# A change to a kernel

A Trainium2 kernel in raw Bass. Each change is traced through the code before it is run; then its result is given, and at the end why.

## The inputs

From the reference program:

~~~python
D_MODEL = 1024
BATCH = 1
SEQ = 1024
DEPTH = 2
CTX_LEN = 256
GRID_W = 64
N_MIXERS = 2
N_HEADS = 16
N_KV_HEADS = 4
HEAD_DIM = D_MODEL // N_HEADS
GROUP = N_HEADS // N_KV_HEADS
Q_WIDTH = N_HEADS * HEAD_DIM
KV_WIDTH = N_KV_HEADS * HEAD_DIM
WINDOW = 128
Q_BLOCK = 128
ROPE_BASE = 10000.0
AXIS_ROT = HEAD_DIM // 2
F_GROUPS = 4
N_EXPERTS = 64
TOP_K = 8
N_EXPERT_GROUPS = 8
TOPK_GROUPS = 4
EXPERT_FF = D_MODEL // 4
SHARED_FF = D_MODEL // 4
ROUTED_SCALE = 2.5
MOE_BLOCK = 128
N_ATTN_LAYERS = (DEPTH + N_MIXERS - 1) // N_MIXERS
N_FNET_LAYERS = DEPTH // N_MIXERS
DEEPNORM_ALPHA = (2.0 * DEPTH) ** 0.25
DEEPNORM_BETA = (8.0 * DEPTH) ** -0.25
LN_EPS = 1e-5
MOD_EPS = 1e-6
kernel_name = "hybrid_swa_fnet_moe_diffusion_trunk"
_drawn_inputs = setup_inputs
def setup_inputs(seed: int = 0) -> dict:
    key = jax.random.key(seed)
    ks = jax.random.split(key, 20)
    f32 = jnp.float32
    D = D_MODEL
    def nrm(k, shape, s):
        return jax.random.normal(k, shape, f32) * s
    qkv_col_scale = jnp.concatenate([jnp.ones((Q_WIDTH + KV_WIDTH,), f32),
                                     jnp.full((KV_WIDTH,), DEEPNORM_BETA, f32)])
    return {
        "x": nrm(ks[0], (BATCH, SEQ, D), 1.0),
        "c": nrm(ks[1], (BATCH, D), 1.0),
        "ctx": nrm(ks[2], (BATCH, CTX_LEN, D), 1.0),
        "c_ctx": nrm(ks[3], (D,), 1.0),
        "w_ada": nrm(ks[4], (DEPTH, D, 6 * D), D ** -0.5),
        "b_ada": nrm(ks[5], (DEPTH, 6 * D), 0.02),
        "ln_g": 1.0 + nrm(ks[6], (DEPTH, 2, D), 0.02),
        "ln_b": nrm(ks[7], (DEPTH, 2, D), 0.02),
        "attn_w_qkv": nrm(ks[8], (N_ATTN_LAYERS, D, Q_WIDTH + 2 * KV_WIDTH), D ** -0.5) * qkv_col_scale,
        "attn_w_o": nrm(ks[9], (N_ATTN_LAYERS, Q_WIDTH, D), Q_WIDTH ** -0.5 * DEEPNORM_BETA),
        "attn_sinks": nrm(ks[10], (N_ATTN_LAYERS, N_HEADS), 0.5),
        "fnet_w": nrm(ks[11], (N_FNET_LAYERS, D, D), D ** -0.5 * DEEPNORM_BETA),
        "router_w": nrm(ks[12], (DEPTH, D, N_EXPERTS), D ** -0.5),
        "router_bias": nrm(ks[13], (DEPTH, N_EXPERTS), 0.01),
        "exp_w_gate": nrm(ks[14], (DEPTH, N_EXPERTS, D, EXPERT_FF), D ** -0.5),
        "exp_w_up": nrm(ks[15], (DEPTH, N_EXPERTS, D, EXPERT_FF), D ** -0.5),
        "exp_w_down": nrm(ks[16], (DEPTH, N_EXPERTS, EXPERT_FF, D), EXPERT_FF ** -0.5 * DEEPNORM_BETA),
        "sh_w_gate": nrm(ks[17], (DEPTH, D, SHARED_FF), D ** -0.5),
        "sh_w_up": nrm(ks[18], (DEPTH, D, SHARED_FF), D ** -0.5),
        "sh_w_down": nrm(ks[19], (DEPTH, SHARED_FF, D), SHARED_FF ** -0.5 * DEEPNORM_BETA),
    }
def setup_inputs(seed=0):
    import zlib
    import numpy as np
    out = dict(_drawn_inputs(seed))
    spreads = {}
    factors = {'attn_sinks': 8.0}
    for name, (base, spread) in spreads.items():
        noise = np.random.default_rng([zlib.crc32(name.encode()), seed]).standard_normal(out[name].shape)
        drawn = base * np.exp(spread * noise) if base else spread * noise
        out[name] = __import__('jax').numpy.asarray(drawn.astype(out[name].dtype))
    for name, factor in factors.items():
        out[name] = (out[name] * factor).astype(out[name].dtype)
    return out
~~~

## The kernel

This version passes the check below. Parts that the changes do not touch are left out, as marked.

~~~python
from contextlib import ExitStack
import numpy as np
import concourse.bass as bass
from concourse import mybir
F32 = mybir.dt.float32
BF16 = mybir.dt.bfloat16
I32 = mybir.dt.int32
U32 = mybir.dt.uint32
ALU = mybir.AluOpType
ACT = mybir.ActivationFunctionType
AX = mybir.AxisListType.X
ds = bass.ds
P = 128
# ... lines 14 to 17 left out
NT = SEQ // P
CT = CTX // P
HEADS, KV_HEADS, HD = 16, 4, 64
# ... lines 21 to 53 left out
    def __init__(self, eng, sem, base=0):
        self.eng, self.sem, self.base, self.n = eng, sem, base, 0
# ... lines 56 to 75 left out
def at_least(eng, sem, value):
    if not isinstance(value, int) or value > 0:
        eng.wait_ge(sem, value)
# ... lines 79 to 84 left out
    first, last = {}, {}
# ... lines 86 to 112 left out
    before = np.where(p[:, None] <= p[None, :], 0, gone)
    after = np.where(p[None, :] <= p[:, None], 0, gone)
# ... lines 115 to 135 left out
        turns, _, last = schedule(l)
        small[:, 5 + l] = len(turns) + 1 + p
        small[0, 5 + l] = last[EXPERTS - RING] + 2
    for half in range(2):
# ... lines 140 to 157 left out
def trunk(nc, A, out):
# ... lines 159 to 166 left out
    with ExitStack() as whole:
        stages = []
        def pools(ctx):
            stages.append(None)
            tag = f"_{len(stages)}"
            def sb(name, shape, dt=F32):
                return ctx.enter_context(nc.sbuf_tensor(name + tag, shape, dt))
            def ps(name, shape, dt=F32):
                return ctx.enter_context(nc.psum_tensor(name + tag, shape, dt))
            def sem(name):
                made.append(nc.alloc_semaphore(name + tag))
                return made[-1]
# ... lines 179 to 184 left out
            return sb, ps, sem
        sb, _, sem = pools(whole)
        ident = sb("ident", [P, P])
# ... lines 188 to 194 left out
        scatter_sems = [[[sem(f"added_l{l}_{par}{half}") for half in range(2)] for par in range(2)] for l in range(DEPTH)]
# ... lines 196 to 202 left out
        def fetch_early(sp, layer):
            if layer == 0:
                sp.dma_start(mod[:, 0:2 * D], acc_dram[:, 0]).then_inc(early_sum_in, 16)
            else:
                for j, name in enumerate(("ln_g", "ln_b")):
                    sp.dma_start(mod[:, j * D:(j + 1) * D], A[name][layer, 1:2].to_broadcast([P, D])).then_inc(early_ln_in, 16)
        def load_sums(sp, layer, t, buf, slot):
            sp.dma_start(buf, y_dram[layer][2 * t * P:2 * (t + 1) * P].rearrange("(i q) d -> q i d", q=P)
                         ).then_inc(summed_in[layer][slot], 16)
# ... lines 212 to 257 left out
        def project_qkv(kT, v, modc, mask, sink):
# ... lines 259 to 264 left out
            with ExitStack() as ctx:
                sb, ps, sem = pools(ctx)
# ... lines 267 to 287 left out
                psT = ps("psT", [P, KT, P])
                psQ = ps("psQ", [P, 3, 512])
                psqT = ps("psqT", [P, KT, P])
                pskT = ps("pskT", [P, KV_HEADS, P])
# ... lines 292 to 310 left out
                bursts = {(s, half): 0 for s in range(N + 2) for half in range(2)}
# ... lines 312 to 322 left out
                with nc.Block(no_gpsimd_drain=True) as block:
                    @block.sync
                    def _(sp):
# ... lines 326 to 329 left out
                        def later_slice(n):
# ... lines 331 to 334 left out
                            elif j >= 3:
# ... lines 336 to 349 left out
                        sp.dma_start(ident[:], A["ident"]).then_inc(ident_in, 16)
# ... lines 351 to 361 left out
                        sp.dma_start(sink[:], A["attn_sinks"][0:1].to_broadcast([P, HEADS])).then_inc(first_in, 16)
# ... lines 363 to 365 left out
                        for s in range(2, N + 2):
                            for half in range(2):
                                for n in range(begin[s, half], begin[s, half] + bursts[s, half]):
# ... lines 369 to 386 left out
                    def _(dve):
# ... lines 388 to 394 left out
                        dve.tensor_copy(rows[:], silu[:].unsqueeze(3).to_broadcast([P, 2, KT, B])).then_inc(rows_done, 1)
# ... lines 396 to 416 left out
                        def rotate(s, t):
# ... lines 418 to 422 left out
                            cs = rope[:, t:t + 1, 0:HD].to_broadcast([P, n, HD])
                            sn = rope[:, t:t + 1, HD:2 * HD].rearrange("p a (x b c) -> p a x b c", b=2, c=HD // 4)
                            dve.tensor_tensor(t1.rearrange("p (h d) -> p h d", d=HD),
                                              qk[:].rearrange("p (h d) -> p h d", d=HD), cs, ALU.mult)
                            src = qk[:].rearrange("p (h x b c) -> p h x b c", x=2, b=2, c=HD // 4)
                            dst = t2.rearrange("p (h x b c) -> p h x b c", x=2, b=2, c=HD // 4)
                            for half in range(2):
                                for b in range(2):
                                    last = dve.tensor_tensor(dst[:, :, half, b, :], src[:, :, half, 1 - b, :],
                                                             sn[:, :, half, b, :].to_broadcast([P, n, HD // 4]), ALU.mult)
                            link(last)
                            dve.tensor_tensor(t1[:, 0:QW], t1[:, 0:QW], t2[:, 0:QW], ALU.add)
                            twice = lambda b: b[:, QW:].rearrange("p (h d) -> p h d", d=HD).unsqueeze(2).to_broadcast([P, KV_HEADS, 2, HD])
                            dve.tensor_tensor(kr[:], twice(t1), twice(t2), ALU.add).then_inc(rope_done, 1)
                        def add_slices(s, half):
                            for n in range(begin[s, half], begin[s, half] + bursts[s, half]):
                                l, q, k, h = place(n)
                                dve.wait_ge(later_in[n % len(later)], 16 * (n // len(later) + 1))
                                at_least(dve, acc_done, n - 1)
# ... lines 442 to 446 left out
                                else:
# ... lines 448 to 450 left out
                                    elif k == 0 and h == 0:
# ... lines 452 to 458 left out
                        for s in range(N + 2):
# ... lines 460 to 463 left out
                            elif s < N:
# ... lines 465 to 469 left out
                            if 0 <= s - 2 < N:
                                dve.wait_ge(T_done, s - 1)
                                slot = s - 2 + NT + 2 if s - 2 < CT else s - 2 - CT + 1
                                dve.tensor_copy(kT[:, :, slot * P:(slot + 1) * P], pskT[:]).then_inc(kT_done, 1)
                            if 0 <= s - 1 < CT:
                                dve.wait_ge(kv_done, s)
                                after(dve, T_done, s - 1, 1)
                                kk = qk[:, QW:].rearrange("p (h d) -> p h d", d=HD)
                                dve.tensor_copy(kr[:], kk.unsqueeze(2).to_broadcast([P, KV_HEADS, 2, HD])).then_inc(rope_done, 1)
                            elif CT <= s - 1 < N:
# ... lines 480 to 484 left out
                    def _(act):
# ... lines 486 to 488 left out
                        for n, i in enumerate((1, 0)):
                            act.activation(stage[:, i], acc[i], ACT.Copy).then_inc(staged, 1)
                        for n, to in enumerate((modc[:, 0:D], mod[:, 0:D])):
                            act.wait_ge(spread_mm, n + 1)
                            act.activation(to, flat2(psQ[:, 0:2]), ACT.Copy).then_inc(shift_done, 1)
                        def whole_rows(g):
                            act.wait_ge(sum_mm, g + 1)
                            act.activation(mod[:, (2 + g) * D:(3 + g) * D], psT[:].rearrange("p k c -> p (k c)"), ACT.Copy).then_inc(sum_done, 1)
                        for s in range(N + 2):
                            if 0 <= s - 1 < N:
                                is_ctx = s - 1 < CT
                                act.wait_ge(mm_done, s)
                                slot = s - 1 + NT + 2 if is_ctx else s - 1 - CT + 1
                                act.activation(v[:, slot], psQ[:, 2, KVW:], ACT.Copy)
                                after(act, rope_done, s - 1, 1)
                                act.activation(qk[:, QW:], psQ[:, 2, 0:KVW], ACT.Copy).then_inc(kv_done, 1)
                            if s < N:
                                act.wait_ge(uT_mm, s + 1)
                                after(act, mm_done, s, 1)
                                act.activation(uT[:], psT[:], ACT.Copy).then_inc(uT_done, 1)
                            if CT <= s - 1 < N:
                                act.activation(qk[:, 0:QW], psQ[:, 0:2].rearrange("p a b -> p (a b)"), ACT.Copy).then_inc(qk_done, 1)
                            if s >= N:
                                whole_rows(2 * (s - N))
                            if CT <= s - 2 < N:
                                t = s - 2 - CT
                                act.wait_ge(T_done, s - 1)
                                at_least(act, q_out, t * 16)
                                act.activation(qT[:], psqT[:], ACT.Copy).then_inc(qT_done, 1)
# ... lines 518 to 520 left out
                    def _(pe):
# ... lines 522 to 542 left out
                        def whole_rows(g):
# ... lines 544 to 546 left out
                            at_least(pe, sum_done, g)
# ... lines 548 to 552 left out
                        for s in range(N + 2):
# ... lines 554 to 571 left out
                            if s < N:
                                pe.wait_ge(u_done, s + 1)
                                after(pe, uT_done, s, 1)
                                for k in range(KT):
                                    last = pe.transpose(psT[:, k], u[:, k * P:(k + 1) * P], ident[:])
# ... lines 577 to 579 left out
                            if 0 <= s - 2 < N:
# ... lines 581 to 583 left out
                                if not is_ctx:
                                    after(pe, qT_done, s - 2 - CT, 1)
                                    for k in range(KT):
                                        pe.transpose(psqT[:, k], t1[:, k * P:(k + 1) * P], ident[:])
                                for h in range(KV_HEADS):
                                    last = pe.transpose(pskT[:, h], kr[:, h].rearrange("p a d -> p (a d)"), ident[:])
# ... lines 590 to 592 left out
        def attend(kT, v, w_o, oT, first_q, mask, sink):
            W = 3 * P
            S = W + CTX
            SC = HD ** -0.5
            H, KC, PAIRS = HEADS, S // P, HEADS // 2
            N = NT * PAIRS
            with ExitStack() as ctx:
                sb, ps, sem = pools(ctx)
                qT = first_q[:].rearrange("p (i k c) -> p i k c", i=2, k=KT)
                identb = sb("identb", [P, P], BF16)
                nsink = sb("nsink", [P, H])
                mx, nm = sb("mx", [P, 2, 2]), sb("nm", [P, H])
# ... lines 605 to 623 stand in the diff
                    return t, (2 * c + a) * 4 + 2 * half
                def near_tiles(t):
                    return range(max(0, t - 1), min(NT, t + 2))
                def width(p):
                    near = len(near_tiles(p // PAIRS)) * P
                    return near, near + CTX
                def slot(t, j):
                    near = near_tiles(t)
                    return near[j] + 1 if j < len(near) else NT + 2 + j - len(near)
# ... lines 633 to 635 left out
                with nc.Block(no_gpsimd_drain=True) as block:
                    @block.sync
                    def _(sp):
# ... lines 639 to 641 left out
                        for a in range(2):
                            for c in range(2):
                                first = (2 * c + a) * 4 * HD
                                sp.dma_start(w_o[a * HD:(a + 1) * HD, 4 * c:4 * c + 4],
                                             A["attn_w_o"][0, first:first + 4 * HD].rearrange("(i p) n -> p i n", p=HD)).then_inc(w_in, 16)
                        def clear(n):
                            if n == 0:
                                sp.dma_start(u_dram[DUMMY:, :].rearrange("p (h c) -> p h c", h=2),
                                             zero.unsqueeze(1).to_broadcast([P, 2, D // 2])).then_inc(zero_out, 16)
                                return
                            l, j, h = (n - 1) // 4, (n - 1) // 2 % 2, (n - 1) % 2
                            half = y_dram[l].rearrange("(n p j) (h c) -> j h p n c", p=P, j=2, h=2)
                            if j == 1:
                                sp.dma_start(half[1, h], zero.unsqueeze(1).to_broadcast([P, YROWS // P, D // 2])).then_inc(zero_out, 16)
                            else:
                                sp.dma_start(half[0, h, :, NT], zero).then_inc(zero_out, 16)
                        def share_of(n):
                            sp.wait_ge(den_lifted, n + 1)
                            at_least(sp, o_done, n)
                            sp.dma_start(den_dram, den_rows[:]).then_inc(rows_out, 16)
                            sp.wait_ge(rows_out, 16 * n + 16)
                            for a in range(2):
# ... lines 664 to 670 stand in the diff
                                load(t)
                            share_of(n)
                            if n < 1 + 4 * DEPTH:
                                clear(n)
                        sp.wait_ge(w_in, 64)
                        sp.wait_ge(zero_out, 16 + 64 * DEPTH)
# ... lines 677 to 682 stand in the diff
                        dve.tensor_scalar(nsink[:], sink[:], -1.0, None, ALU.mult).then_inc(set_up, 1)
                        dve.wait_ge(set_up, 2)
                        def largest(p, j):
                            dve.wait_ge(score_mm, p + 1)
                            at_least(dve, max_done, p - 1)
                            dve.tensor_reduce(mx[:, p % 2, j:j + 1], halves_of(p, pair[p % 2])[j], AX, ALU.max).then_inc(own, 1)
                        def shift(p):
                            t, h = heads(p)
                            dve.wait_ge(own, 2 * p + 2)
                            if p % 4 == 0:
                                at_least(dve, sink_in, p // 4 - 1)
                                at_least(dve, exp_done, 2 * (p - 4))
                            dve.scalar_tensor_tensor(out=nm[:, h:h + 2], in0=mx[:, p % 2], scalar=-SC, in1=nsink[:, h:h + 2],
                                                     op0=ALU.mult, op1=ALU.min).then_inc(max_done, 1)
                        def copy(p):
                            q = p // 2
                            dve.wait_ge(T_first, p + 1)
                            at_least(dve, pv_mm, 2 * q - 2)
                            two = pT[:, q % 2, p % 2 * 2:p % 2 * 2 + 2].rearrange("p s c -> p (s c)")
                            dve.tensor_copy(two[:, 0:512], pair[p % 2][:, 0:512]).then_inc(copied_d, 1)
                        def sinks(n):
                            c = n % 2
                            dve.wait_ge(max_done, 4 * n + 4)
                            at_least(dve, den_done, n)
                            dve.tensor_tensor(es[:], sink[:, 8 * c:8 * c + 8], nm[:, 8 * c:8 * c + 8], ALU.add).then_inc(sink_in, 1)
                        def denominators(n):
                            c = n % 2
                            dve.wait_ge(sink_done, n + 1)
                            dve.wait_ge(exp_done, 8 * n + 8)
                            at_least(dve, den_mm, n)
                            dve.tensor_tensor(es[:], rs[:, 8 * c:8 * c + 8], es[:], ALU.add).then_inc(den_own, 1)
                            dve.wait_ge(den_own, n + 1)
# ... lines 715 to 723 stand in the diff
                        for p in range(N + 2):
                            if p + 1 < N:
                                largest(p + 1, 0)
                            if p < N:
                                copy(p)
                            if p + 1 < N:
                                largest(p + 1, 1)
                                shift(p + 1)
                            if p % 4 == 2 and p < N:
# ... lines 733 to 740 stand in the diff
                            t, h = heads(p)
                            act.wait_ge(max_done, p + 1)
                            at_least(act, T_rest, p - 1)
                            if p % 4 == 0:
                                at_least(act, den_done, p // 4 - 1)
                            for j in range(2):
                                act.activation(prob[:, p % 2, j, 0:width(p)[1]], halves_of(p, pair[p % 2])[j], ACT.Exp, scale=SC,
                                               bias=nm[:, h + j:h + j + 1], accum_out=rs[:, h + j:h + j + 1]).then_inc(exp_done, 1)
                        def copy(p):
                            q = p // 2
                            act.wait_ge(T_rest, p + 1)
                            at_least(act, pv_mm, 2 * q - 2)
                            two = pT[:, q % 2, p % 2 * 2:p % 2 * 2 + 2].rearrange("p s c -> p (s c)")
                            act.activation(two[:, 512:2 * width(p)[1]], pair[p % 2][:, 512:2 * width(p)[1]], ACT.Copy).then_inc(copied_a, 1)
                        def sinks(n):
                            act.wait_ge(sink_in, n + 1)
                            act.activation(es[:], es[:], ACT.Exp).then_inc(sink_done, 1)
# ... lines 758 to 764 stand in the diff
                            if p % 4 == 2:
                                sinks(p // 4)
                            if p >= 4 and p % 4 == 0:
# ... lines 768 to 774 stand in the diff
                        def scores(p):
                            t, h = heads(p)
                            kv, k = h // 4, h // 2
                            if p % PAIRS == 0:
# ... lines 779 to 784 stand in the diff
                            far = [kT[j * HD:(j + 1) * HD, kv, (NT + 2) * P:(NT + 2) * P + CTX] for j in range(2)]
                            if len(tiles) < 3:
                                for j in range(2):
                                    last = pe.matmul(sc[j][:, W:S], q[j], far[j], start=True, stop=True)
                                last.then_inc(far_mm, 1)
# ... lines 790 to 795 left out
                                pe.wait_ge(far_mm, p + 1)
                                for j in (1, 0):
                                    pe.matmul(sc[j][:, 0:W], q[j], near[j], start=True, stop=False)
                            edge = [i for i, k in enumerate(tiles) if k != t]
                            for j in range(2):
# ... lines 801 to 810 stand in the diff
                                        pe.wait_ge(exp_done, 2 * p + 2)
                                    last = pe.transpose(halves_of(p, pair[p % 2])[j][:, k * P:(k + 1) * P], prob[:, p % 2, j, k * P:(k + 1) * P], ident[:])
                                if S == 512 and j == 0:
                                    last.then_inc(T_first, 1)
                            last.then_inc(T_rest, 1)
                        def values(q, some):
                            t, qd = divmod(q, 4)
                            c, half = divmod(qd, 2)
                            if some[0] == 0:
# ... lines 820 to 826 stand in the diff
                                    continue
# ... lines 828 to 847 stand in the diff
                                scores(p + 2)
        def mix(layer, src, w, logits, place, moving, ids, skey, slots, small,
                hot, pad, idx, xg, own_sems, first_mm, yo_out, load_in, load_down, expert, keep_y):
            with ExitStack() as ctx:
                sb, ps, sem = pools(ctx)
# ... lines 853 to 895 left out
                psT = ps("mixT", [P, KT, P])
                psY = ps("mixY", [P, 2, 512])
                psG = ps("mixG", [P, 2, FF])
                psR = ps("mixR", [P, 512])
                psD = ps("mixD", [P, 2, 512])
# ... lines 901 to 919 left out
                with nc.Block(no_gpsimd_drain=True) as block:
                    @block.sync
                    def _(sp):
                        for j, name in enumerate(("ln_g", "ln_b")):
                            sp.dma_start(lnp[:, j], A[name][layer, 0:1].to_broadcast([P, D])).then_inc(lnp_in, 16)
# ... lines 925 to 928 left out
                        sp.dma_start(bias[:], A["router_bias"][layer:layer + 1].to_broadcast([P, E])).then_inc(r_in, 16)
# ... lines 930 to 961 left out
                    def _(dve):
                        tt, ts = dve.tensor_tensor, dve.tensor_scalar
                        def norms(t):
# ... lines 965 to 970 left out
                            at_least(dve, u_out[t % 2], t // 2 * 16)
# ... lines 972 to 974 left out
                        def turn_blocks(t):
                            dve.wait_ge(u_done, t + 1)
                            at_least(dve, uT_done, t)
# ... lines 978 to 986 left out
                        for t in range(NT):
                            norms(t)
                            if t == 1:
                                dve.wait_ge(sh_in, 64)
                                tt(wd[:], wd[:], gate2.unsqueeze(1).to_broadcast([P, FK, D]), ALU.mult).then_inc(wd_done, 1)
# ... lines 992 to 1000 left out
                        tt(fold, ident[:, 0:E], ident[:, E:], ALU.add)
                        link(tt(sel, sc, bias[:].unsqueeze(1).to_broadcast([P, NT, E]), ALU.add))
# ... lines 1003 to 1020 left out
                        link(tt(sel.rearrange("p t (g e) -> p t g e", g=GROUPS), sel.rearrange("p t (g e) -> p t g e", g=GROUPS),
                                gm.unsqueeze(3).to_broadcast([P, NT, GROUPS, per]), ALU.add))
# ... lines 1023 to 1039 left out
                        link(tt(wt, wt, tot.unsqueeze(2).to_broadcast([P, NT, E]), ALU.mult))
# ... lines 1041 to 1050 left out
                        dve.tensor_copy(keys, keycol.to_broadcast([P, P]))
# ... lines 1052 to 1067 left out
                        for _, rr, begin, at, n in turns[0]:
                            last = tt(hot[:, 0, :, at:at + n], place[:, :, rr:rr + 1].to_broadcast([P, NT, n]),
                                      slots[:, begin:begin + n].unsqueeze(1).to_broadcast([P, NT, n]), ALU.is_equal)
# ... lines 1071 to 1082 left out
                    def _(act):
                        act.activation(first_use[:], ones[:, 0:1], ACT.Sigmoid)
                        def move_u(t):
# ... lines 1086 to 1088 left out
                            for m in range(P // UNIT):
                                for a in range(P // UNIT):
                                    last = act.activation(uT[m * UNIT:(m + 1) * UNIT, t % DEEP, :, a * UNIT:(a + 1) * UNIT],
                                                          parts[a * UNIT:(a + 1) * UNIT, m], ACT.Copy)
                            last.then_inc(uT_done, 1)
                        def turn_u():
                            act.wait_ge(uT_mm, 1)
                            after(act, g_mm, LAST, DEEP)
                            act.activation(uT[:, LAST % DEEP], psT[:], ACT.Copy).then_inc(uT_done, 1)
                        def turn_h(t):
                            act.wait_ge(hT_mm, t + 1)
                            act.activation(hT[:, t], psR[:, 256:512], ACT.Copy).then_inc(hT_done, 1)
                        def lift(p):
                            act.wait_ge(s_mm, p + 1)
                            act.activation(scoresT[:], psR[:, 0:P], ACT.Copy).then_inc(s_done, 1)
                        def keep(p):
                            act.wait_ge(l_mm, p + 1)
                            act.activation(logits[:, 2 * p:2 * p + 2].rearrange("p t e -> p (t e)"), psR[:, P:2 * P], ACT.Copy).then_inc(l_done, 1)
# ... lines 1107 to 1110 left out
                        def store(t):
                            act.wait_ge(d_mm, t + 1)
                            at_least(act, yo_out[t % 2], t // 2 * 16)
                            act.activation(yo[t % 2], psD[:].rearrange("p a b -> p (a b)"), ACT.Copy).then_inc(yo_done, 1)
                        for t in range(NT):
# ... lines 1116 to 1125 left out
                            if t in (3, 5, 7):
                                lift((t - 3) // 2)
# ... lines 1128 to 1135 left out
                        lift(3)
# ... lines 1137 to 1151 left out
                        act.activation(catT.rearrange("p t c -> p (t c)"), psT[:].rearrange("p t c -> p (t c)"), ACT.Copy).then_inc(catT_done, 1)
                        turn_h(a + 3)
                        act.wait_ge(place_done, 1)
                        act.activation(moving[:, :, :, 3], psM[:, :, E:], ACT.Copy).then_inc(high_done, 1)
                        store(7)
                    @block.tensor
                    def _(pe):
# ... lines 1159 to 1166 left out
                        def turn_u(t):
                            pe.wait_ge(u_done, t + 1)
                            for k in range(KT):
                                last = pe.transpose(psT[:, k], u[:, t % 2, k * P:(k + 1) * P], ident[:])
# ... lines 1171 to 1191 left out
                        def turn_scores(p):
                            pe.wait_ge(s_done, p + 1)
                            pe.transpose(psR[:, P:2 * P], scoresT[:], ident[:]).then_inc(l_mm, 1)
# ... lines 1195 to 1263 left out
        def experts(layer, place, moving, ids, skey, ring, slots, small, w_in, wd_in, load_in, load_down, expert, spent,
# ... lines 1265 to 1271 left out
            with ExitStack() as ctx:
                sb, ps, sem = pools(ctx)
# ... lines 1274 to 1302 left out
                caps_in, ks_done, gen_own, rows_done, rows_out, table_in = (sem(n) for n in (
# ... lines 1304 to 1324 left out
                def all_scattered(eng, halves=(0, 1)):
                    for half in halves:
                        for par in range(2):
                            eng.wait_ge(added[par][half], 16 * scatters(par, half))
# ... lines 1329 to 1332 left out
                with nc.Block(no_gpsimd_drain=True) as block:
                    @block.sync
                    def _(sp):
                        sp.dma_start(caps[:], A["caps"][layer:layer + 1].to_broadcast([P, E])).then_inc(caps_in, 16)
# ... lines 1337 to 1340 left out
                        for s in range(RING, E):
# ... lines 1342 to 1349 left out
                            if s == 24:
                                sp.wait_ge(rows_done, 1)
                                sp.dma_start(table_dram, rowi[:]).then_inc(rows_out, 16)
                                sp.wait_ge(rows_out, 16)
# ... lines 1354 to 1363 left out
                        if layer == 0:
                            for j, name in enumerate(("ln_g", "ln_b")):
                                sp.dma_start(early_norm[:, j], A[name][layer, 1:2].to_broadcast([P, D])).then_inc(norm_in, 16)
# ... lines 1367 to 1424 left out
                    def _(dve):
# ... lines 1426 to 1464 left out
                        def spread(b, par, free):
# ... lines 1466 to 1608 left out
                    def _(act):
# ... lines 1610 to 1620 left out
                        def rows(b, par, lag):
                            rows_read(act, b)
                            after(act, g_mm, b, lag)
                            act.activation(xT[:, par, KT // 2:], psX[:, KT // 2:], ACT.Copy).then_inc(xT_a, 1)
# ... lines 1625 to 1628 left out
                        def turned(b, par, n):
                            act.wait_ge(H_mm, n)
                            act.wait_ge(d_mm, b)
                            act.activation(hT[:, par], psH[:, 0:FF], ACT.Copy).then_inc(hT_done, 1)
# ... lines 1633 to 1768 left out
        def finish(layer, y, held):
            SLOTS, Z, OUT = len(y), 3, 4
            with ExitStack() as ctx:
                sb, ps, sem = pools(ctx)
# ... lines 1773 to 1782 left out
                with nc.Block(no_gpsimd_drain=True) as block:
# ... lines 1784 to 1836 left out
                    def _(act):
                        for t in range(NT):
# ... lines 1839 to 1841 left out
                            act.activation(nmean[:, at], sm[:, at], ACT.Copy, scale=-1.0 / D).then_inc(mean_done, 1)
# ... lines 1843 to 1852 left out
        def fourier(layer, fT, w_f, y, held, lnp):
# ... lines 1854 to 1859 left out
            with ExitStack() as ctx:
                sb, ps, sem = pools(ctx)
# ... lines 1862 to 1894 left out
                with nc.Block(no_gpsimd_drain=True) as block:
# ... lines 1896 to 1998 left out
                    def _(act):
# ... lines 2000 to 2009 left out
                        def rows(q):
                            act.wait_ge(row_mm, q + 1)
                            if q == 0:
                                act.activation(first, rowacc[0], ACT.Copy).then_inc(staged, 1)
# ... lines 2014 to 2016 left out
                            else:
                                act.activation(stage[:, q - 1], rowacc[q], ACT.Copy).then_inc(staged, 1)
# ... lines 2019 to 2021 left out
                        def spread(q):
                            act.wait_ge(m_out, 32)
                            act.dma_start(mod[:, q * WIDE:(q + 1) * WIDE], row_dram[q - 1:q].to_broadcast([P, WIDE])).then_inc(m_in, 16)
                        def mean(i):
# ... lines 2026 to 2029 left out
                            act.activation(nmean[:, at], sm[:, at], ACT.Copy, scale=-1.0 / D).then_inc(u_own, 1)
                            act.wait_ge(u_own, 2 * i + 1)
                            act.activation(us, xs, ACT.Square, bias=nmean[:, at], accum_out=ss[:, at]).then_inc(u_asked, 1)
                        def normal(i):
                            at = slice(i, i + 1)
                            act.wait_ge(u_ready, i + 1)
                            act.activation(nb[:, at], nmean[:, at], ACT.Copy, scale=rstd[:, at]).then_inc(u_own, 1)
                            act.wait_ge(u_own, 2 * i + 2)
                            act.activation(u[:, i % U], x[:, TURN[i]], ACT.Identity, scale=rstd[:, at], bias=nb[:, at]).then_inc(u_made, 1)
                        def turned(k):
                            act.wait_ge(T_mm, k + 1)
                            at_least(act, feat_mm, 2 * (k - 1))
                            act.activation(uT[k % 2], psT, ACT.Copy).then_inc(uT_done, 1)
                        def features(k):
                            for c in range(2):
                                act.wait_ge(feat_mm, 2 * k + c + 1)
                                act.activation(F[:, k, c * 512:(c + 1) * 512], psF[:, c], ACT.Copy).then_inc(F_done, 1)
# ... lines 2047 to 2070 left out
                        act.activation(ny[:, 0:512:2], ne[:, 0:FGW], ACT.Copy).then_inc(ny_done, 1)
                        act.activation(ny[:, 1:512:2], no, ACT.Copy).then_inc(ny_done, 1)
                        act.activation(ny[:, 512:SEQ:2], ne[:, FGW:0:-1], ACT.Copy).then_inc(ny_done, 1)
                        act.activation(ny[:, 513:SEQ:2], no[:, ::-1], ACT.Copy).then_inc(ny_done, 1)
                        for g in range(FG):
                            act.wait_ge(B_mm, g + 1)
                            at_least(act, used, g - 1)
                            act.activation(Bs[:, g % 2, :, 0:FGW], banks[:, 3 * (g % 2) + 2].rearrange("p (a k) -> p a k", a=2), ACT.Copy).then_inc(Bs_done, 1)
# ... lines 2079 to 2203 left out
        def beside(ctx, name, shape):
            return ctx.enter_context(nc.sbuf_tensor(name, shape, F32, side="right"))
# ... lines 2206 to 2236 left out
~~~

## The check

Each version is built for the chip and then run in the instruction-level simulator with its race detector on. The run must end, and the outputs must be finite and agree with the reference within bounds. A version can fail by a data race, a semaphore race, a deadlock, NaN or inf, wrong values, a read of memory that it has not written, or a refusal by the build. The simulator fills memory that was never written with NaN and refuses most reads of bytes that still belong to an earlier tile.

## Change 1, to the kernel above

~~~diff
--- before.py
+++ after.py
@@ -605,19 +605,21 @@
                 rs, es, den = sb("row_sum", [P, H]), sb("sink_exp", [P, H // 2]), sb("den", [P, H // 2])
                 share = sb("share", [P, 4, P])
                 den_rows = sb("den_rows", [8, P])
+                spread = sb("den_spread", [P, 4, 2, HD])
                 prob = sb("prob", [P, 2, 2, S])
                 pT = sb("pT", [P, 2, 4, S])
                 zero = logits[:].rearrange("p t e -> p (t e)")
                 pair = [ps(f"pair{i}", [P, 1536]) for i in range(2)]
-                psO, psR = ps("att_o", [P, 4, P]), ps("att_den", [P, 4, P])
+                two_psO = [ps(f"att_o{i}", [P, 4, P]) for i in range(2)]
+                last_group, free_cols = 2 * NT - 1, pair[0][0:8, 1280:1280 + P]
                 set_up, own = sem("att_set_up"), sem("att_own")
                 q_in = [sem(f"q_in{i}") for i in range(2)]
                 w_in, zeroed, zero_out = sem("w_o_in"), sem("zero_rows_done"), sem("zero_rows_out")
                 far_mm, score_mm, max_done, exp_done = sem("far_mm"), sem("score_mm"), sem("max_done"), sem("exp_done")
                 T_first, T_rest, copied_a, copied_d, pv_mm, o_done = (sem(n) for n in (
                     "probT_first", "probT_rest", "probT_a", "probT_d", "pv_mm", "o_done"))
-                sink_in, sink_done, den_own, den_done, den_mm, den_lifted, rows_out, share_in = (sem(n) for n in (
-                    "sink_in", "sink_done", "den_own", "den_done", "den_mm", "den_lifted", "den_rows_out", "share_in"))
+                sink_in, sink_done, den_own, den_done, den_mm, den_lifted, rows_out, share_in, last_spread, last_turned, last_share = (sem(n) for n in (
+                    "sink_in", "sink_done", "den_own", "den_done", "den_mm", "den_lifted", "den_rows_out", "share_in", "last_spread", "last_turned", "last_share"))
                 def heads(p):
                     t, j = divmod(p, PAIRS)
                     c, half, a = j // 4, j // 2 % 2, j % 2
@@ -664,7 +666,7 @@
                                 sp.dma_start(share[a * HD:(a + 1) * HD],
                                              den_dram[4 * a:4 * a + 4].unsqueeze(0).to_broadcast([HD, 4, P])).then_inc(share_in, 16)
                         sp.wait_ge(zeroed, 1)
-                        for n in range(2 * NT):
+                        for n in range(last_group):
                             if n % 2 == 1 and n + 3 < 2 * NT:
                                 t = (n + 3) // 2
                                 sp.wait_ge(score_mm, PAIRS * (t - 1))
@@ -677,6 +679,9 @@
                     @block.gpsimd
                     def _(pool):
                         pool.memset(zero, 0.0).then_inc(zeroed, 1)
+                        pool.wait_ge(den_done, last_group + 1)
+                        pool.tensor_copy(spread[:], den[:].rearrange("p (a i) -> p i a", a=2).unsqueeze(3).to_broadcast([P, 4, 2, HD])
+                                         ).then_inc(last_spread, 1)
                     @block.vector
                     def _(dve):
                         dve.tensor_copy(identb[:], ident[:]).then_inc(set_up, 1)
@@ -715,9 +720,12 @@
                             dve.reciprocal(den[:], es[:]).then_inc(den_done, 1)
                         def divide(n):
                             t, c = n // 2, n % 2
-                            dve.wait_ge(share_in, 32 * n + 32)
+                            if n < last_group:
+                                dve.wait_ge(share_in, 32 * n + 32)
+                            else:
+                                dve.wait_ge(last_share, 1)
                             dve.wait_ge(pv_mm, 4 * n + 4)
-                            dve.tensor_tensor(oT[:, 4 * c:4 * c + 4, t * P:(t + 1) * P], psO[:], share[:], ALU.mult).then_inc(o_done, 1)
+                            dve.tensor_tensor(oT[:, 4 * c:4 * c + 4, t * P:(t + 1) * P], two_psO[n % 2][:], share[:], ALU.mult).then_inc(o_done, 1)
                         largest(0, 0)
                         largest(0, 1)
                         shift(0)
@@ -733,8 +741,9 @@
                                 sinks(p // 4)
                             if p % 4 == 3 and p < N:
                                 denominators(p // 4)
-                            if p >= 5 and p % 4 == 1:
+                            if p >= 7 and p % 4 == 3:
                                 divide(p // 4 - 1)
+                        divide(last_group)
                     @block.scalar
                     def _(act):
                         def exps(p):
@@ -758,7 +767,7 @@
                         def lift(n):
                             act.wait_ge(den_mm, n + 1)
                             at_least(act, share_in, 32 * n)
-                            act.activation(den_rows[:], psR[0:8, 0], ACT.Copy).then_inc(den_lifted, 1)
+                            act.activation(den_rows[:], free_cols, ACT.Copy).then_inc(den_lifted, 1)
                         exps(0)
                         for p in range(N):
                             copy(p)
@@ -768,7 +777,9 @@
                                 lift(p // 4 - 1)
                             if p + 1 < N:
                                 exps(p + 1)
-                        lift(N // 4 - 1)
+                        act.wait_ge(last_turned, 1)
+                        act.wait_ge(o_done, last_group)
+                        act.activation(share[:], two_psO[(last_group + 1) % 2][:], ACT.Copy).then_inc(last_share, 1)
                     @block.tensor
                     def _(pe):
                         pe.wait_ge(set_up, 1)
@@ -779,6 +790,8 @@
                                 at_least(pe, q_in[t % 2], t // 2 * 16)
                             at_least(pe, copied_a, p - 1)
                             at_least(pe, copied_d, p - 1)
+                            if p % 4 == 2:
+                                at_least(pe, den_lifted, p // 4)
                             sc, tiles, (W, S) = halves_of(p, pair[p % 2]), near_tiles(t), width(p)
                             q = [qT[j * HD:(j + 1) * HD, t % 2, k] for j in range(2)]
                             near = [kT[j * HD:(j + 1) * HD, kv, slot(t, 0) * P:slot(t, 0) * P + W] for j in range(2)]
@@ -801,10 +814,22 @@
                                 over = sc[j][:, 0:W].rearrange("p (s c) -> p s c", c=P)[:, edge[0]:edge[-1] + 1:2]
                                 last = pe.matmul(over, identb[:], mask[:, tiles[edge[0]] - t + 1:tiles[edge[-1]] - t + 2:2], start=False, stop=True)
                             last.then_inc(score_mm, 1)
+                        def turn_last():
+                            pe.wait_ge(last_spread, 1)
+                            pe.wait_ge(o_done, last_group)
+                            for i in range(4):
+                                last = pe.transpose(two_psO[(last_group + 1) % 2][:, i], spread[:, i].rearrange("p a d -> p (a d)"), ident[:])
+                            last.then_inc(last_turned, 1)
+                        def denominators(n):
+                            pe.wait_ge(den_done, n + 1)
+                            at_least(pe, den_lifted, n)
+                            pe.transpose(free_cols, den[:], ident[:]).then_inc(den_mm, 1)
                         def turn(p):
                             S = width(p)[1]
                             for j in range(2):
                                 pe.wait_ge(exp_done, 2 * p + j + 1)
+                                if j == 1 and p >= 4 and p % 4 == 0:
+                                    denominators(p // 4 - 1)
                                 for k in range(S // P):
                                     if j == 0 and k == 512 // P:
                                         last.then_inc(T_first, 1)
@@ -820,7 +845,7 @@
                                 pe.wait_ge(copied_a, 2 * q + 2)
                                 pe.wait_ge(copied_d, 2 * q + 2)
                                 if half == 0:
-                                    at_least(pe, o_done, 2 * t + c)
+                                    at_least(pe, o_done, 2 * t + c - 1)
                             S = width(2 * q)[1]
                             for j in some:
                                 if j >= S // P:
@@ -828,20 +853,16 @@
                                 for a in range(2):
                                     kv = 2 * c + a
                                     heads_T = pT[:, q % 2, 2 * a:2 * a + 2].rearrange("p s c -> p (s c)")[:, 0:2 * S].rearrange("p (s c) -> p s c", s=2)
-                                    last = pe.matmul(psO[a * HD:(a + 1) * HD, 2 * half:2 * half + 2], v[:, slot(t, j), kv * HD:(kv + 1) * HD],
+                                    last = pe.matmul(two_psO[c][a * HD:(a + 1) * HD, 2 * half:2 * half + 2], v[:, slot(t, j), kv * HD:(kv + 1) * HD],
                                                      heads_T[:, :, j * P:(j + 1) * P], start=j == 0, stop=j == S // P - 1)
                             last.then_inc(pv_mm, 1)
-                        def denominators(n):
-                            pe.wait_ge(den_done, n + 1)
-                            at_least(pe, den_lifted, n)
-                            pe.transpose(psR[0:8, 0], den[:], ident[:]).then_inc(den_mm, 1)
                         scores(0)
                         scores(1)
                         for p in range(N + 2):
                             if p < N:
                                 turn(p)
-                            if p >= 4 and p % 4 == 0:
-                                denominators(p // 4 - 1)
+                            if p == N:
+                                turn_last()
                             if p >= 2:
                                 values(p // 2 - 1, range(0, 3) if p % 2 == 0 else range(3, KC))
                             if p + 2 < N:
~~~

### Trace

1. The hunks, in order.
- Allocation: `spread` is added, [P,4,2,64] fp32, 2048 bytes per partition. `psO`/`psR` become `two_psO[0..1]`. `free_cols` = `pair[0][0:8, 1280:1408]`. Three semaphores are added.
- SP: the loop over `n` runs 0..14 instead of 0..15.
- Pool: waits for `den_done` 16, then copies `den` into `spread`.
- DVE: `divide` reads `two_psO[n % 2]` and waits on `last_share` for n=15. It moves from p=4n+5 to p=4n+7, and `divide(last_group)` follows the loop.
- ACT: `lift` reads `free_cols`. The last lift becomes a copy of `two_psO[0]` into `share`.
- PE: `scores` gains a `den_lifted` wait. `denominators` moves into `turn`, `turn_last` is new, `values` writes `two_psO[c]`, and its `o_done` bound drops by one.

2. PSUM space. Each `pair` is 1536 fp32 = 3 banks, so two take 6 banks. Each `att_o` is 4*128*4 = 2048 bytes, one bank. The total is 8 of 8. SBUF grows by 2 KiB; the total cannot be formed from the printed lines.

3. Do the score halves reach columns 1280..1407? The largest S is 384+256 = 640. `halves_of` is unprinted, but both `copy` functions read the two halves as one run, 0:512 and `512:2 * width(p)[1]`, ending at 1280. The spare columns are disjoint from them, yet they lie in bank 2 of `pair[0]`, which also holds columns 1024..1279. Bank collisions therefore need checking.

4. Who touches that bank when `denominators(m-1)` writes it? It is issued in `turn(4m)` at j=1, behind `pe.wait_ge(exp_done, 2 * p + j + 1)`, so both exps have finished reading. The exps came after `max_done`, so `largest` has finished too. `copy(4m-2)` on ACT was awaited by `scores(4m)` through `copied_a` >= 4m-1. DVE `copy(4m)` may run after `T_first`, but it reads 0:512, bank 0. ACT `copy(4m)` waits for `T_rest`, posted after the whole turn. `at_least(pe, den_lifted, n)` protects the previous row block. No overlapping access remains at this write.

5. Does the lift collide with the next scores? ACT runs `copy(4m)` then `lift(m-1)`. `scores(4m+2)` refills `pair[0]`, and its `copied_a` >= 4m+1 wait covers only the copy. The new line `if p % 4 == 2: at_least(pe, den_lifted, p // 4)` requires `den_lifted` >= m. With m=1, `scores(6)` wants 1, posted by `lift(0)`. With m=15, `scores(62)` wants 15, posted by `lift(14)` at ACT p=60. That line orders the bank.

6. Can the transposes issued after the denominator transpose damage its data? Those at j=1 land in bank 2 when S=640. The Trainium skill's PSUM page says a first-matmul flag clears bits over the bank, not data. None of these transposes accumulates, and the next scores start only after the lift. The rows survive until they are lifted.

7. Does the new PE wait for `den_done` close a cycle? At `turn(4)` PE needs `den_done` 1, from DVE iteration 3. That iteration needs `score_mm` 5 (PE iteration 2), `T_first` 4 (`turn(3)`), `exp_done` 8 (ACT `exps(3)`) and `sink_done` 1 (ACT iteration 2). All precede. At `scores(4m+2)`, PE needs `lift(m-1)`, which needs `share_in` 32(m-1), hence `share_of(m-2)`, hence `o_done` >= m-2, meaning `divide(m-3)` at DVE iteration 4m-5. For m=8 that is `divide(5)` at iteration 27, needing `pv_mm` 24 from PE iteration 25, while PE is at 32. Progress holds.

8. SP's load waits: odd n up to 11 load a tile, and removing n=15 drops none. `clear` ends at n=8. `share_of(14)` needs `den_lifted` 15 and `o_done` 14, the latter from `divide(13)` at DVE 59. The shortened loop loses nothing needed.

9. Output buffers. Group g begins in `values` at PE iteration 4g+2 and waits for `o_done` >= g-1. Group 2 (t=1, c=0) waits for 1, meaning `divide(0)`, the last reader of `two_psO[0]`. Group 15 waits for 14, meaning `divide(13)`, the reader of `two_psO[1]`. The divide of group g-1 reads the other bank. Within a bank, half 1's start flag clears bits only after half 0's sums are complete, and a=0/a=1 occupy different quadrants. The reduced bound matches two buffers.

10. The last group: DVE p=63 runs `copy(63)`, `denominators(15)` (needs `den_mm` 15, posted in `turn(60)`), then `divide(14)`, which needs `share_in` 480 and `pv_mm` 60. PE posts pv 60 in iteration 61. Then `den_done` is 16 and `o_done` 15. Pool copies; PE at p=64 passes `last_spread` and `o_done` 15 and transposes into `two_psO[0]`. ACT waits for `last_turned` and `o_done` 15, then overwrites `share`. PE continues with `values(31)` into bank `two_psO[1]` and reaches `pv_mm` 64 at iteration 65. `divide(15)` then passes both waits.

11. Could ACT's write to `share` race with the DMA of group 14 or with DVE's read of it? The DMA is behind `share_in`, awaited by `divide(14)`, whose completion posts `o_done` 15; ACT waits for exactly that. For `two_psO[0]`, `divide(14)` was awaited by PE as well. Both chains are complete.

12. Are the last values in the right layout? The DMA gives `share[64a+d, i, q] = den[q, 4a+i]`. `spread[q, i, a, d]` is `den[q, 4a+i]`, by the view "p (a i) -> p i a". Transposing `spread[:, i]` yields row 64a+d, column q. The results are equal, including the bytes for every i: 4*2*64 elements are written before PE reads them.

13. Legality. Pool's operands are both SBUF with three free dimensions, partition first; PSUM is touched only by PE, ACT and DVE. Each transpose is fp32 [128,128] into fp32 PSUM, or [128,8] into [8,128]. `den` is not rewritten after `den_done` 16, so Pool's read is stable. The block skips the Pool drain, but PE's `last_spread` wait proves the copy finished. Only `lift` and `denominators` print a use of `psR`, and both were changed.

14. Weighing: no fault appears. The riskiest new access is the lift from bank 2 of `pair[0]` beside the next scores, closed by the `den_lifted` wait in `scores`. The remaining uncertainty is the unprinted SBUF and semaphore totals. The forecast is that the version passes.

Verdict before the run: it passes the check (chance of passing: 90 in 100).

### Result

The version passed the check.

## Why change 1 passed

A near version failed with a data race:

~~~text
PsumBankConflict: PSUM bank conflict (core 0): Activation READ(pair0_5) and the earlier PE WRITE(pair0_5) both use PSUM bank 2, partitions 0-31, and nothing orders them: the earlier instruction is PE instruction #642 and engine Activation is only synchronized with PE instructions through #641.
Prior Instruction I-3325 :  PE Matmult wait:S[den_lifted_5]>=1 out=[dt.float32@pair0_5_set+1280:[[1536, 8], [1, 128]]] in=[dt.float32@ident_1_set:[[128, 128], [1, 128]], dt.float32@den_5_set:[[8, 128], [1, 8]]] start_tensor_calc=True stop_tensor_calc=True is_transpose=True tile_size=(128, 32) tile_position=(0, 0)  update:S[den_mm_5]++1
[cut]
~~~

From that version to this one (the hunks that bear on the fault; one other is left out):

~~~diff
--- before.py
+++ after.py
@@ -791,4 +791,6 @@
                             at_least(pe, copied_a, p - 1)
                             at_least(pe, copied_d, p - 1)
+                            if p % 4 == 2:
+                                at_least(pe, den_lifted, p // 4)
                             sc, tiles, (W, S) = halves_of(p, pair[p % 2]), near_tiles(t), width(p)
                             q = [qT[j * HD:(j + 1) * HD, t % 2, k] for j in range(2)]
@@ -813,8 +815,20 @@
                                 last = pe.matmul(over, identb[:], mask[:, tiles[edge[0]] - t + 1:tiles[edge[-1]] - t + 2:2], start=False, stop=True)
                             last.then_inc(score_mm, 1)
+                        def turn_last():
+                            pe.wait_ge(last_spread, 1)
+                            pe.wait_ge(o_done, last_group)
+                            for i in range(4):
+                                last = pe.transpose(two_psO[(last_group + 1) % 2][:, i], spread[:, i].rearrange("p a d -> p (a d)"), ident[:])
+                            last.then_inc(last_turned, 1)
+                        def denominators(n):
+                            pe.wait_ge(den_done, n + 1)
+                            at_least(pe, den_lifted, n)
+                            pe.transpose(free_cols, den[:], ident[:]).then_inc(den_mm, 1)
                         def turn(p):
                             S = width(p)[1]
                             for j in range(2):
                                 pe.wait_ge(exp_done, 2 * p + j + 1)
+                                if j == 1 and p >= 4 and p % 4 == 0:
+                                    denominators(p // 4 - 1)
                                 for k in range(S // P):
                                     if j == 0 and k == 512 // P:
@@ -860,6 +864,4 @@
                             if p == N:
                                 turn_last()
-                            elif p >= 4 and p % 4 == 0:
-                                denominators(p // 4 - 1)
                             if p >= 2:
                                 values(p // 2 - 1, range(0, 3) if p % 2 == 0 else range(3, KC))
~~~

The easiest break is bank 2 of `pair[0]`. `free_cols` (1280:1408) shares it with columns 1024..1279, so disjoint columns give no safety: the skill's PSUM page makes bank × quadrant the unit, and the message applies it.

In the near version `denominators` followed the whole of `turn(p)`, after `last.then_inc(T_rest, 1)`. ACT's `copy(p)` waits on `T_rest` and on a `pv_mm` count posted before that turn, so its read of `512:2 * width(p)[1]` was unordered with the denominator transpose. The message fits: PE #642 writes at +1280 after `den_lifted_5` >= 1 (n = 1, p = 8), and Activation is synchronized through #641, likely the last transpose of `turn(8)`. The reader is likely `copy(8)`, since `lift(1)` waits for that transpose. At p = 4 the width is 512, so the copy ends at 1024 and misses bank 2.

Here `if j == 1 and p >= 4 and p % 4 == 0:` places the write after both exps and before `T_rest`, which then covers it.

The near version also lacked `at_least(pe, den_lifted, p // 4)` in `scores`. That line orders `lift` before `scores(4m+2)`; its omission alone is not run.

On a chip. No chip run of this version is shown, and a pass in the simulator leaves that open.

The trace in hindsight. Step 4 decided it: "ACT `copy(4m)` waits for `T_rest`, posted after the whole turn" orders the very pair the near version's message most likely names. Step 5 closes the other access to the bank, the lift beside the next scores.

Step 6 says the transposes "at j=1 land in bank 2 when S=640". With halves laid end to end, as the copies read them, k = 0..2 fill 640..1023 in bank 1, and only k = 3 and 4 fill 1024..1279 in bank 2.

The half layout rests on the unprinted `halves_of`; the message's +1280 row agrees with the spare column start. The pass settles the open doubt about the SBUF and semaphore totals for the build.

To carry over. When a result is moved into spare columns of a PSUM bank already in use, check that each other engine's access to that bank and quadrant is ordered against both the new write and its read. A semaphore posted before the new write does not cover it.
